# A change to a kernel

A Trainium2 kernel in raw Bass. Each change is traced through the code before it is run; then its result is given, and at the end why.

## The inputs

From the reference program:

~~~python
D_MODEL = 1024
BATCH = 1
SEQ = 128
DEPTH = 1
DEC_BATCH = 1
DEC_SEQ = 512
PAST_LEN = 128
GRID_W = 64
D_SSD = D_MODEL
HEADDIM = 64
N_HEADS = D_SSD // HEADDIM
N_BC_GROUPS = 2
D_STATE = 128
D_CONV = 4
CHUNK = 128
CONV_DIM = D_SSD + 2 * N_BC_GROUPS * D_STATE
D_POOL = D_MODEL
POOL_WINDOWS = (2, 4, 8, 16)
N_POOL_GROUPS = len(POOL_WINDOWS)
POOL_GROUP_W = D_POOL // N_POOL_GROUPS
D_MIX = D_SSD + D_POOL
D_IN_PROJ = D_SSD + CONV_DIM + 2 * N_HEADS + D_POOL
N_EXPERTS = 16
N_EXPERT_GROUPS = 4
EXPERTS_PER_GROUP = N_EXPERTS // N_EXPERT_GROUPS
TOP_K = 2
D_FF_EXPERT = D_MODEL // 2
EPS = 1e-6
kernel_name = "hybrid_ssd_pool_moe_diffusion_step"
F32 = jnp.float32
_drawn_inputs = setup_inputs
def setup_inputs(seed: int = 0) -> dict:
    key = jax.random.key(seed)
    ks = jax.random.split(key, 26)
    def nrm(k, shape, scale):
        return jax.random.normal(k, shape, jnp.float32) * scale
    dt0 = jnp.exp(jax.random.uniform(ks[10], (DEPTH, 2, N_HEADS), jnp.float32)
                  * (math.log(0.1) - math.log(0.001)) + math.log(0.001))
    return {
        "x_prompt": nrm(ks[0], (BATCH, SEQ, D_MODEL), 1.0),
        "x_sample": nrm(ks[1], (DEC_BATCH, DEC_SEQ, D_MODEL), 1.0),
        "state_ssm": nrm(ks[2], (DEC_BATCH, DEPTH, 2, N_HEADS, HEADDIM, D_STATE), 0.1),
        "c": nrm(ks[3], (DEC_BATCH, D_MODEL), 1.0),
        "c_ctx": nrm(ks[4], (D_MODEL,), 1.0),
        "w_ada": nrm(ks[5], (DEPTH, D_MODEL, 6 * D_MODEL), 0.5 * D_MODEL ** -0.5),
        "b_ada": nrm(ks[6], (DEPTH, 6 * D_MODEL), 0.02),
        "norm1_w": 1.0 + nrm(ks[7], (DEPTH, D_MODEL), 0.02),
        "w_in": nrm(ks[8], (DEPTH, D_MODEL, D_IN_PROJ), D_MODEL ** -0.5),
        "conv_w": nrm(ks[9], (DEPTH, D_CONV, CONV_DIM), D_CONV ** -0.5),
        "conv_b": nrm(ks[11], (DEPTH, CONV_DIM), 0.02),
        "dt_bias": dt0 + jnp.log(-jnp.expm1(-dt0)),
        "a_log": jnp.log(jax.random.uniform(ks[12], (DEPTH, 2, N_HEADS), jnp.float32, 1.0, 16.0)),
        "d_skip": 1.0 + nrm(ks[13], (DEPTH, 2, N_HEADS), 0.1),
        "ssd_norm_w": 1.0 + nrm(ks[14], (DEPTH, D_SSD), 0.02),
        "pool_w": nrm(ks[15], (DEPTH, N_POOL_GROUPS, POOL_GROUP_W, POOL_GROUP_W), POOL_GROUP_W ** -0.5),
        "pool_scale": 1.0 + nrm(ks[16], (DEPTH, D_POOL), 0.1),
        "w_out": nrm(ks[17], (DEPTH, D_MIX, D_MODEL), D_MIX ** -0.5),
        "norm2_w": 1.0 + nrm(ks[18], (DEPTH, D_MODEL), 0.02),
        "w_router": nrm(ks[19], (D_MODEL, N_EXPERTS), D_MODEL ** -0.5),
        "router_bias": nrm(ks[20], (N_EXPERTS,), 0.01),
        "w_gate": nrm(ks[21], (DEPTH, N_EXPERTS, D_MODEL, D_FF_EXPERT), D_MODEL ** -0.5),
        "w_up": nrm(ks[22], (DEPTH, N_EXPERTS, D_MODEL, D_FF_EXPERT), D_MODEL ** -0.5),
        "w_down": nrm(ks[23], (DEPTH, N_EXPERTS, D_FF_EXPERT, D_MODEL), D_FF_EXPERT ** -0.5),
        "final_norm_w": 1.0 + nrm(ks[24], (D_MODEL,), 0.02),
    }
def setup_inputs(seed=0):
    import zlib
    import numpy as np
    out = dict(_drawn_inputs(seed))
    spreads = {}
    factors = {'ssd_norm_w': 3.315, 'norm2_w': 2.959, 'final_norm_w': 2.851}
    for name, (base, spread) in spreads.items():
        noise = np.random.default_rng([zlib.crc32(name.encode()), seed]).standard_normal(out[name].shape)
        drawn = base * np.exp(spread * noise) if base else spread * noise
        out[name] = __import__('jax').numpy.asarray(drawn.astype(out[name].dtype))
    for name, factor in factors.items():
        out[name] = (out[name] * factor).astype(out[name].dtype)
    return out
~~~

## The kernel

This version passes the check below. Parts that the changes do not touch are left out, as marked.

~~~python
from contextlib import ExitStack
import numpy as np
import concourse.bass as bass
import concourse.mybir as mybir
from concourse.alu_op_type import AluOpType as ALU
F32 = mybir.dt.float32
BF16 = mybir.dt.bfloat16
I32 = mybir.dt.int32
ACT = mybir.ActivationFunctionType
AX_X = mybir.AxisListType.X
P = 128
D = 1024
KT = D // P
CTX, LAT = 128, 512
TOK = CTX + LAT
NJ = TOK // P
GRID_W = 64
ROWS = LAT // GRID_W
H, HD, N = 16, 64, 128
HG = H // 2
E, EG, EPG = 16, 4, 4
# ... lines 22 to 27 left out
MAX_TILES = 26
SLOTS = MAX_TILES * P
RING = 3
CHUNK = 4096
# ... lines 32 to 41 left out
class Steps:
    def __init__(self, eng, sem):
        self.eng, self.sem, self.n = eng, sem, 0
    def __call__(self, ins):
        self.n += 1
        ins.then_inc(self.sem, 1)
        self.eng.wait_ge(self.sem, self.n)
def trunk_kernel(nc, consts, bconsts, vecs, rows, inv, norm2, fnorm, x, states0, w_ring, w_late, b_late, w_dt, w_pool, w_router,
                 w_exp, y_out, s_out):
    ctx = ExitStack()
    with ctx:
        def sb(name, shape, dt=F32):
            return ctx.enter_context(nc.sbuf_tensor(name, shape, dt))
        def sem(name):
            return ctx.enter_context(nc.semaphore(name))
        ada_rows = nc.dram_tensor("ada_rows", [4, 2, D], F32).ap()
        h2_dram = nc.dram_tensor("h2_dram", [TOK, D], F32).ap()
        slot_out = nc.dram_tensor("slot_out", [SLOTS - P, D], F32).ap()
        ring = sb("ring", [P, RING, CHUNK])
        ex = sb("ex", [P, 12288])
        yT = sb("yT", [P, KT, TOK])
        xs = sb("xs", [P, NJ, D])
# ... lines 64 to 77 left out
        silc = sb("silc", [P, 2 * KT])
# ... lines 79 to 84 left out
        dsum = sb("dsum", [P, H])
# ... lines 86 to 89 left out
        dt_, a_, ncum, ecum, dec, etot, sc0, sc1 = (dts[:, i, :] for i in range(8))
        dtdec = dec
        xt = ex[:, 0:NJ * D].rearrange("p (j d) -> p j d", j=NJ)
        XP = 131 + 515
        xpad = [ex[:, i * XP:(i + 1) * XP] for i in range(2)]
        cacc = [ex[:, 1300 + i * XP:1300 + i * XP + 643] for i in range(2)]
# ... lines 96 to 104 stand in the diff
        xdt = ex[:, 8192:8192 + 2 * D].rearrange("p (i d) -> p i d", i=2)
        xdd = ex[:, 10240:10240 + 2 * D].rearrange("p (i d) -> p i d", i=2)
# ... lines 107 to 111 left out
        adaw = [zf[:, i * 2048:(i + 1) * 2048].rearrange("p (k c) -> p k c", k=4) for i in range(2)]
        acc = [zf[:, 4096:5120], ex[:, 2600:3624]]
# ... lines 114 to 116 left out
        yt = [bf_[:, 640:1152], ex[:, 11776:12288]]
        wbufs = [ex[:, 10240 + i * 512:10240 + (i + 1) * 512].rearrange("p (q t) -> p q t", q=4) for i in range(3)]
        sout = [zf[:, 2048 + d * D:2048 + (d + 1) * D] for d in range(2)]
        split_r = [ex[0:32, 8192 + i * TOK:8192 + (i + 1) * TOK] for i in range(2)]
        mid = zf[0:32, 4096:4416].bitcast(BF16)
        zbuf = [btf[:, i * 512:(i + 1) * 512] for i in range(2)]
        junk_x = uf[:, 0:D]
# ... lines 124 to 130 stand in the diff
        def pooled_banks(i):
            if i < 4:
                return (psb[1][:, 256:384], psb[0][:, :]) if i % 2 == 0 else (psb[7][:, 0:CTX], psb[6][:, :])
            return psb[3 + 2 * (i % 2)][:, 0:CTX], psb[2 + 2 * (i % 2)][:, :]
        psb = [ctx.enter_context(nc.psum_tensor(f"bank{i}", [P, 512], F32)) for i in range(8)]
# ... lines 136 to 141 stand in the diff
        s_ar = sem("ada_rows_product")
        s_g2w = [sem(f"gate2_chunk_{i}_loaded") for i in range(2)]
# ... lines 144 to 148 left out
        s_adr = sem("late_ada_rows_ready")
        s_ada = sem("ada_sums")
        s_accs = sem("ada_partial_sums")
        s_acc = sem("ada_half_summed")
        s_wo3 = sem("last_output_weights_loaded")
        s_yf = sem("gated_outputs_final")
        s_used = sem("ring_chunks_used")
        s_wdt = sem("dt_weights_loaded")
# ... lines 157 to 163 left out
        s_silc = sem("silu_c_ready")
# ... lines 165 to 174 left out
        s_dif = sem("decay_exponents_ready")
# ... lines 176 to 184 left out
        s_pu = sem("windows_pooled")
# ... lines 186 to 191 left out
        s_tabs = sem("decay_tables_split")
        s_g = sem("bc_products")
        s_gs = sem("bc_products_copied")
        s_xdd = sem("x_decayed")
# ... lines 196 to 199 left out
        s_xdt = sem("x_dt_ready")
# ... lines 201 to 203 left out
        s_dg = sem("diagonal_products")
        s_off = sem("state_outputs")
        s_yp = sem("ssd_state_outputs_read")
        s_yc = sem("ssd_outputs_combined")
        s_ys = sem("ssd_squares_summed")
        s_yss = sem("ssd_squares_joined")
        s_ytr = sem("ssd_outputs_transposed")
        s_yT = sem("ssd_outputs_ready")
        s_ads = sem("ada_rows_stored")
        s_rowl = sem("ada_rows_loaded")
        s_row2 = sem("late_rows_loaded")
        s_xr = sem("x_reloaded")
        s_op = sem("output_products")
        s_x1 = sem("residual_ready")
# ... lines 218 to 229 left out
        s_zero = sem("slot_tokens_cleared")
# ... lines 231 to 251 left out
        x1 = xs
        wo = [ring[:, 2, :], ring[:, 0, :], ring[:, 1, :], hf[:, 0:CHUNK]]
        g1row = ex[:, 0:2 * D].rearrange("p (c d) -> p c d", c=2)
        a2row = ex[:, 2 * D:4 * D].rearrange("p (c d) -> p c d", c=2)
        w_g2 = [ex[:, (4 + 4 * i) * D:(8 + 4 * i) * D] for i in range(2)]
# ... lines 257 to 264 left out
        wrt = gtf[:, D:D + P].rearrange("p (k e) -> p k e", e=E)
# ... lines 266 to 274 left out
        ygb = ex[:, 0:2 * NJ * D].rearrange("p (n d) -> p n d", d=D)
        ri = sb("ri", [P, 64], I32)
        idx = sb("idx", [P, 2], I32)
        token_of = sb("token_of", [P, MAX_TILES + 1], I32)
        gate = sb("gate", [P, 2 * NJ])
        dtf = dts[:, :, :].rearrange("p a b -> p (a b)")
        rw_a, rw_b = dtf[:, 0:768], ring[:, 2, :]
        n_sh, n_ex = rw_a[:, 0:80], rw_a[:, 80:160]
        at_pos = zf[:, 2 * D:2 * D + 2 * NJ * P].rearrange("p (i n) -> p i n", n=P)
        in_tile = zf[:, 3328:3328 + 2 * NJ * MAX_TILES].rearrange("p (i n) -> p i n", n=MAX_TILES)
        onehotb = sb("onehotb", [P, NJ * E], BF16)
# ... lines 286 to 288 left out
        def _(sp):
            sp.dma_start(cst[:], consts).then_inc(s_const, 16)
            sp.dma_start(bcst, bconsts).then_inc(s_const, 16)
            sp.dma_start(vec[:], vecs).then_inc(s_const, 16)
            sp.dma_start(row[:], rows.to_broadcast([P, R_ALL])).then_inc(s_const, 16)
            def load_ring(n):
                if n >= RING:
# ... lines 296 to 327 stand in the diff
            sp.dma_start(wo[3], w_ring[NCH]).then_inc(s_wo3, 16)
            sp.wait_ge(s_dg, NJ * HG)
            sp.wait_ge(s_yc, 2 * NJ)
            sp.wait_ge(s_op, 2)
            for i in range(2):
                sp.dma_start(w_g2[i], w_ring[NCH + 1 + i]).then_inc(s_g2w[i], 16)
            sp.wait_ge(s_h2, NJ)
            for c in range(6):
                if c in (2, 4):
                    sp.wait_ge(s_g2p, c // 2)
                sp.dma_start(ex[:, c * 2048:(c + 1) * 2048], w_exp[0, c]).then_inc(s_w_in[c], 16)
            sp.wait_ge(s_rt, 1)
            k_tiles = sp.value_load(ri[0:1, 60:61], min_val=16, max_val=25)
            with sp.Fori(1, k_tiles) as i:
                e = sp.value_load(ri[0:1, bass.ds(i, 1)], min_val=0, max_val=E - 1)
                for c in range(6):
                    if c < FT:
                        sp.wait_ge(s_gu, i * FT + (c + 1 - FT))
                    else:
                        sp.wait_ge(s_dn, i * 2 + (c - FT + 1))
                    sp.dma_start(ex[:, c * 2048:(c + 1) * 2048], w_exp[e, c]).then_inc(s_w_in[c], 16)
            for j in range(NJ):
                sp.wait_ge(s_fo, j + 1)
                sp.dma_start(y_out[j * P:(j + 1) * P, :], fout[j % 2]).then_inc(s_ost[j % 2], 16)
            sp.wait_ge(s_ost[0], 48)
            sp.wait_ge(s_ost[1], 32)
            sp.wait_ge(s_sout, 32)
        @block.tensor
        def _(pe):
# ... lines 357 to 365 stand in the diff
            for m in range(16):
# ... lines 367 to 369 left out
            mm.then_inc(s_ar, 1)
# ... lines 371 to 387 left out
            pe.wait_ge(s_wdt, 16)
            for j in range(NJ):
                for k in range(KT):
                    mm = pe.matmul(psb[1][:, j * 32:(j + 1) * 32], hT[:, k, j * P:(j + 1) * P],
                                   wdt[:, k * 32:(k + 1) * 32], start=(k == 0), stop=(k == KT - 1))
            mm.then_inc(s_dtp, 1)
            def turn_conv(t):
                f = t if t < 2 else t + 2
                pe.wait_ge(s_cs, f + 1)
                if t == 0:
                    pe.wait_ge(s_adr, 6)
# ... lines 399 to 405 left out
            for f in range(20):
                n = 4 + f // 4
                pe.wait_ge(s_ring[n % RING], 16 * (n // RING + 1))
                if f >= 3:
                    pe.wait_ge(s_vr if f - 3 < KT else s_pad, f - 2 if f - 3 < KT else f - 2 - KT)
                w = ring[:, n % RING, :].rearrange("p (k c) -> p k c", k=KT)
# ... lines 412 to 417 left out
                if f % 4 == 3:
                    pe.wait_ge(s_fm, f + 1)
                    pe.sem_inc(s_used, 1)
                if f == 1:
                    pe.wait_ge(s_a, 1)
                    for j in range(NJ):
                        for d, tri in ((0, trif), (1, trib)):
# ... lines 425 to 435 stand in the diff
                                       acc[q % 2][:, c * 512:(c + 1) * 512], start=True, stop=True)
                    mm.then_inc(s_ada, 1)
# ... lines 438 to 443 left out
            def project_z(jg, ks):
                j, g = jg // 2, jg % 2
                w = ring[:, g, :].rearrange("p (k c) -> p k c", k=KT)
                if ks[0] == 0 and jg < 2:
                    pe.wait_ge(s_ring[g], 16 * 4)
# ... lines 449 to 472 left out
            def pool_product(i):
# ... lines 474 to 481 left out
                for lo, hi, o in ((0, CTX, ctx_out), (CTX, TOK, lat_out)):
                    for kk in range(2):
                        mm = pe.matmul(o, gT_pw[:, g, kk, m * P:(m + 1) * P], uT[:, 2 * g + kk, lo:hi],
                                       start=(kk == 0), stop=(kk == 1))
                mm.then_inc(s_pm, 1)
            pe.wait_ge(s_pw, 16)
            pe.wait_ge(s_pu, 8)
            for i in range(4):
                pool_product(i)
            pe.wait_ge(s_tabs, 2)
            for n, (d, j) in enumerate(XDD_ORDER):
                pe.wait_ge(s_xdd, n + 1)
                if j == 0:
                    for i in range(8):
                        mm = pe.matmul(psb[2 + 2 * d + i // 4][:, (i % 4) * P:(i % 4 + 1) * P],
                                       xdd[:, n % 2, i * P:(i + 1) * P],
                                       btok[:, 0, (i // 4) * N:(i // 4 + 1) * N], start=True, stop=True)
                else:
# ... lines 500 to 504 left out
                    for g in range(2):
                        mm = pe.matmul(psb[(6, 0)[n % 2] + g][:, :], btok[:, j, g * N:(g + 1) * N],
                                       xdd[:, n % 2, g * 512:(g + 1) * 512], start=True, stop=True)
# ... lines 508 to 513 left out
            def exponents(i):
                j, hh = i // HG, 2 * (i % HG)
# ... lines 516 to 520 left out
                for d in range(2):
                    c = d * H + hh
                    pe.matmul(o4[:, :, d, :], tabT[d][:, j * P:(j + 1) * P],
                              nstackb[:, c:c + 2].unsqueeze(2).to_broadcast([96, 2, P]), start=False, stop=False,
                              skip_group_check=True)
                for q in range(4):
                    h, d = hh + q // 2, q % 2
                    c = d * H + h
                    mm = pe.matmul(o[:, q * P:(q + 1) * P], stackb[:, c:c + 1].to_broadcast([96, P]),
                                   tabT[d][:, j * P:(j + 1) * P], start=False, stop=True,
                                   skip_group_check=True)
                mm.then_inc(s_e, 1)
            def diagonal(i):
# ... lines 534 to 543 stand in the diff
                        mm = pe.matmul(psb[jg % 2][:, (h % HG) * HD:(h % HG + 1) * HD],
                                       wbuf(i)[:, 2 * q + d, :], xdt[:, d, h * HD:(h + 1) * HD],
                                       start=(d == 0), stop=(d == 1))
                mm.then_inc(s_dg, 1)
# ... lines 548 to 556 left out
            def turn_y(jg):
                pe.wait_ge(s_yc, jg + 1)
                if jg >= 1:
                    pe.wait_ge(s_yT, jg)
                for q in range(4):
                    k = 4 * (jg % 2) + q
                    mm = pe.transpose(psb[7][:, q * P:(q + 1) * P], xs[:, jg // 2, k * P:(k + 1) * P], ident)
                mm.then_inc(s_ytr, 1)
            NS = NJ * HG
            for i in range(NS + 2):
                if i < NS:
                    exponents(i)
                    if i % 4 and i // 4 + 1 < 2 * NJ:
                        project_z(i // 4 + 1, ((), range(0, 3), range(3, 6), range(6, 8))[i % 4])
                        if i // 4 + 1 >= 2 * NJ - 2 and i % 4 == 3:
                            pe.wait_ge(s_z, i // 4 + 2)
                            pe.sem_inc(s_used, 1)
# ... lines 574 to 580 left out
            def project_part(j, hf_, c):
                n = 2 * hf_ + c
                if j == 0:
                    if n == 3:
                        pe.wait_ge(s_wo3, 16)
                    else:
                        pe.wait_ge(s_ring[(11 + n) % RING], 16 * ((11 + n) // RING + 1))
# ... lines 588 to 660 left out
            pe.sem_inc(s_dn, 2)
            with pe.Fori(0, k_tiles) as i:
# ... lines 663 to 676 left out
                for c in range(2):
                    pe.wait_ge(s_w_in[FT + c], i * 16 + 16)
                    w = ex[:, (FT + c) * 2048:(FT + c + 1) * 2048].rearrange("p (k d) -> p k d", k=2)
# ... lines 680 to 687 left out
        def _(act):
# ... lines 689 to 694 left out
            act.activation(silc[:, :], vec[:, V_C:V_C + 16], ACT.Silu).then_inc(s_silc, 1)
# ... lines 696 to 702 left out
            for n in range(4):
                act.wait_ge(s_used, n + 1)
# ... lines 705 to 723 left out
                               bias=vec[:, V_CB + f:V_CB + f + 1]).then_inc(s_cs, 1)
            def store_ada(q):
# ... lines 726 to 735 stand in the diff
                    act.activation(uT[:, f, 0:CTX], psb[q + 1][:, 0:CTX], ACT.Copy)
                    act.activation(uT[:, f, CTX:TOK], psb[q][:, :], ACT.Copy).then_inc(s_vr, 1)
# ... lines 738 to 745 left out
                if f == 2:
                    act.wait_ge(s_dif, 1)
                    act.activation(ecum, ncum, ACT.Exp, scale=-1.0)
                    act.activation(dec, sc0, ACT.Exp)
                    act.activation(etot, sc1, ACT.Exp).then_inc(s_dec, 1)
                if f > KT:
                    silu_conv(f - 1 - KT)
            silu_conv(CONVF - 1)
            act.wait_ge(s_tok, 10)
            act.wait_ge(s_ads, 192)
            for d in range(2):
                act.dma_start(st[:, 0 if d == 0 else 7, :], states0[d]).then_inc(s_st0, 16)
            act.wait_ge(s_g, 1)
            gv = gT[:, :, :, :].rearrange("p j g n -> p (j g n)")
            act.activation(gv[:, 1024:1280], psb[1][:, 0:256], ACT.Copy).then_inc(s_gs, 1)
# ... lines 761 to 782 left out
            def tanh_z(jg):
                act.wait_ge(s_z, jg + 1)
                if jg >= 2:
                    act.wait_ge(s_yc, jg - 1)
                act.activation(zbuf[jg % 2], psb[6][:, :], ACT.Tanh, scale=0.5).then_inc(s_zt, 1)
            def exps(i):
                j, hh = i // HG, 2 * (i % HG)
                act.wait_ge(s_e, i + 1)
                if i >= 3:
                    act.wait_ge(s_dg, i - 2)
                act.activation(wbuf(i)[:, :, :], psb[4 + i % 2][:, :].rearrange("p (q t) -> p q t", q=4),
                               ACT.Exp).then_inc(s_ex, 1)
            def square_y(jg):
                act.wait_ge(s_yc, jg + 1)
                if jg >= 1:
                    act.wait_ge(s_ys, jg)
# ... lines 799 to 807 stand in the diff
            warm(ACT.Sqrt)
# ... lines 809 to 816 left out
            act.dma_start(g1row, ada_rows[0:1].to_broadcast([P, 2, D])).then_inc(s_rowl, 16)
            act.wait_ge(s_yc, 2 * NJ)
            act.dma_start(a2row, ada_rows[2:3].to_broadcast([P, 2, D])).then_inc(s_rowl, 16)
            act.dma_start(b2row, ada_rows[1:2].to_broadcast([P, 2, D])).then_inc(s_row2, 16)
# ... lines 821 to 827 left out
            def exp_logits(part):
                act.wait_ge(s_lm, part + 1)
                lo, hi = (0, (NJ - 2) * E, NJ * E)[part:part + 2]
# ... lines 831 to 843 left out
            act.dma_start(fnrow, fnorm.to_broadcast([P, D])).then_inc(s_fn, 16)
            act.dma_start(g2b, b_late[6:8, :].unsqueeze(0).to_broadcast([2, 2, 512])).then_inc(s_g2b, 16)
# ... lines 846 to 850 left out
            act.dma_start(g2row, ada_rows[3:4].to_broadcast([P, 2, D])).then_inc(s_row2, 16)
# ... lines 852 to 858 left out
            act.sem_inc(s_yo, 2)
            act.sem_inc(s_yst, 16)
            with act.Fori(0, k_tiles) as i:
# ... lines 862 to 870 left out
                act.dma_start(slot_out[bass.ds(i * P, P), :], yo).then_inc(s_yst, 16)
# ... lines 872 to 886 left out
        def _(pool):
# ... lines 888 to 891 left out
            pool.tensor_copy(strictb[:, :], bcst[:, B_STRICT:B_STRICT + P])
# ... lines 893 to 899 stand in the diff
            pool.wait_ge(s_hs, KT)
            pool.wait_ge(s_hc, KT)
# ... lines 902 to 909 stand in the diff
                g = f // 2
# ... lines 911 to 939 left out
                if w // 2 >= ROWS:
# ... lines 941 to 948 left out
                    total = s3.to_broadcast([P, ROWS, GRID_W])
# ... lines 950 to 961 left out
                step(pool.tensor_tensor(m3, total, iv[g][1].rearrange("p (r c) -> p r c", r=ROWS), ALU.mult))
# ... lines 963 to 991 stand in the diff
            pool.wait_ge(s_h2s[1], 32)
# ... lines 993 to 1000 left out
            with pool.Fori(0, k_tiles) as i:
                pool.wait_ge(s_xg, i * 16 + 16)
                pool.sem_inc(s_begun, 1)
# ... lines 1004 to 1006 left out
                pool.sem_inc(s_begun, 1)
                gather()
            pool.wait_ge(s_yst, k_tiles * 16 + 16)
            pool.sem_inc(s_begun, 1)
            pool.wait_ge(s_zero, 16 * (MAX_TILES - 1 - E))
            for j in range(NJ):
                for a in range(2):
                    n = 2 * j + a
                    pool.indirect_dma_start(ygb[:, n, :], None, slot_out,
# ... lines 1016 to 1018 left out
        def _(dve):
            step = Steps(dve, s_dve)
            tt, ts, stt = dve.tensor_tensor, dve.tensor_scalar, dve.scalar_tensor_tensor
# ... lines 1022 to 1024 left out
            for j in range(NJ):
                ts(xt[:, j, :], xt[:, j, :], stat[:, j:j + 1], None, ALU.mult).then_inc(s_xn, 1)
            dve.wait_ge(s_ar, 1)
            tt(modB[:, :], psb[4][:, 0:16], vec[:, V_ADA:V_ADA + 16], ALU.add)
            step(tt(modA[:, :], psb[4][:, 16:32], vec[:, V_ADA + 16:V_ADA + 32], ALU.add))
            stt(modA[:, :], modA[:, :], 1.0, vec[:, V_N1:V_N1 + 16], ALU.add, ALU.mult).then_inc(s_mod, 1)
            dve.wait_ge(s_mod, 1)
            for k in range(KT):
# ... lines 1033 to 1038 stand in the diff
            dve.wait_ge(s_soft, 1)
            step(ts(sc0, dt_, -1.0, None, ALU.mult))
            tt(sc0, sc0, dt_, ALU.max).then_inc(s_soft, 1)
            dve.wait_ge(s_soft, 2)
            step(ts(dt_, dt_, 0.0, None, ALU.max))
            dve.wait_ge(s_soft, 3)
            ts(etot, sc1, 1.0, None, ALU.add).then_inc(s_soft, 1)
            dve.wait_ge(s_soft, 4)
            step(ts(sc0, etot, -1.0, None, ALU.add))
# ... lines 1048 to 1051 left out
            step(tt(sc0, sc0, ncum, ALU.add))
            step(tt(dt_, dt_, sc0, ALU.add))
# ... lines 1054 to 1093 stand in the diff
            dve.tensor_copy(sc1, psb[0][:, 160:320]).then_inc(s_dif, 1)
# ... lines 1095 to 1105 stand in the diff
                dve.tensor_copy(dst[:, 0, :], psb[1][:, 0:P])
                dve.tensor_copy(dst[:, 1:NJ, :], psb[0][:, :].rearrange("p (j n) -> p j n", n=P)).then_inc(s_tok, 1)
            for f in range(CONVF):
                dve.wait_ge(s_pad, f + 1)
                if f >= 2:
                    dve.wait_ge(s_cs, f - 1)
                for q in range(4):
                    wq = vec[:, V_CW + 4 * f + q:V_CW + 4 * f + q + 1]
                    if q == 0:
                        step(ts(cacc[f % 2], xpad[f % 2][:, 0:643], wq, None, ALU.mult))
                    else:
                        ins = stt(cacc[f % 2], xpad[f % 2][:, q:q + 643], wq, cacc[f % 2], ALU.mult, ALU.add)
                        if q < 3:
                            step(ins)
                        else:
                            ins.then_inc(s_conv, 1)
# ... lines 1122 to 1127 left out
            for d in range(2):
                dve.wait_ge(s_tab, d + 1)
                dve.wait_ge(s_g, 1)
                t = tabT[d]
                for lo, hi, src in ((0, CTX, psb[3 + 2 * d][0:32, 0:CTX]), (CTX, TOK, psb[2 + 2 * d][0:32, :])):
                    if d == 0 and lo == 0:
                        dve.wait_ge(s_ads, 192)
                    r1, r2 = split_r[0][:, lo:hi], split_r[1][:, lo:hi]
                    step(dve.tensor_copy(t[0:32, lo:hi], src))
                    step(tt(r1, src, t[0:32, lo:hi], ALU.subtract))
                    step(dve.tensor_copy(mid[:, lo:hi], r1))
                    step(dve.tensor_copy(t[32:64, lo:hi], mid[:, lo:hi]))
                    step(tt(r2, r1, mid[:, lo:hi], ALU.subtract))
                    ins = dve.tensor_copy(t[64:96, lo:hi], r2)
                    if lo == 0:
                        step(ins)
                ins.then_inc(s_tabs, 1)
# ... lines 1145 to 1151 stand in the diff
                d, j = XDD_ORDER[n]
                if j == 0:
# ... lines 1154 to 1158 left out
                c = j * 32 + d * H
                step(tt(heads(st[:, so, :]), heads(st[:, si, :]),
                        etot[:, c:c + H].unsqueeze(2).to_broadcast([P, H, HD]), ALU.mult))
                tt(st[:, so, 0:512], st[:, so, 0:512], psb[b][:, :], ALU.add)
                ins = tt(st[:, so, 512:1024], st[:, so, 512:1024], psb[b + 1][:, :], ALU.add)
                ins.then_inc(s_st, 1)
# ... lines 1165 to 1167 left out
            def decay_scores(i):
                j, hh = i // HG, 2 * (i % HG)
# ... lines 1170 to 1172 left out
                tt(wbuf(i)[:, :, :], wbuf(i)[:, :, :],
                   gT[:, j, hh // HG, :].unsqueeze(1).to_broadcast([P, 4, P]), ALU.mult).then_inc(s_w, 1)
            def silu_z(jg):
                dve.wait_ge(s_zt, jg + 1)
                stt(zbuf[jg % 2], zbuf[jg % 2], 1.0, psb[6][:, :], ALU.add, ALU.mult).then_inc(s_zs, 1)
            def per_head(ap):
                return ap.unsqueeze(2).to_broadcast([P, HG, HD])
            def begin_outputs(jg):
                j, g = jg // 2, jg % 2
                c = j * 32 + g * HG
                ins = tt(heads(yt[0]), heads(xs[:, j, g * 512:(g + 1) * 512]), per_head(dsum[:, g * HG:(g + 1) * HG]), ALU.mult)
                if j:
                    step(ins)
                    dve.wait_ge(s_off, jg - 1)
                    for d in range(2):
                        step(tt(heads(yt[1]), heads(psb[2 + d][:, :]), per_head(ecum[:, c + d * H:c + d * H + HG]),
                                ALU.mult))
                        ins = tt(yt[0], yt[0], yt[1], ALU.add)
                        if d == 0:
                            step(ins)
                ins.then_inc(s_yp, 1)
            def end_outputs(jg):
                j, g = jg // 2, jg % 2
                dve.wait_ge(s_yp, jg + 1)
                dve.wait_ge(s_dg, 4 * (jg + 1))
                step(tt(yt[0], yt[0], psb[jg % 2][:, :], ALU.add))
                dve.wait_ge(s_zs, jg + 1)
                stt(xs[:, j, g * 512:(g + 1) * 512], yt[0], 0.5, zbuf[jg % 2], ALU.mult, ALU.mult).then_inc(s_yc, 1)
                dve.wait_ge(s_yc, jg + 1)
            def copy_y(jg):
                if jg == 0:
                    dve.wait_ge(s_sout, 32)
                dve.wait_ge(s_ytr, jg + 1)
                j, k = jg // 2, 4 * (jg % 2)
# ... lines 1207 to 1215 stand in the diff
                    end_outputs(i // 4 - 1)
                if i % 4 == 3:
# ... lines 1218 to 1222 left out
            tt(stat[:, 5:10].unsqueeze(2), sums[:, :, 0:1], sums[:, :, 1:2], ALU.add).then_inc(s_yss, 1)
# ... lines 1224 to 1234 left out
            def new(*shape):
                n = int(np.prod(shape))
                room[1] += n
                v = room[0][:, room[1] - n:room[1]]
                return v if len(shape) == 1 else v.rearrange("p (a b) -> p a b", b=shape[1])
            def over(ap, n):
                return ap.unsqueeze(2).to_broadcast([P, ap.shape[1], n])
            def across(ap, n):
                return ap.unsqueeze(1).to_broadcast([P, n, ap.shape[1]])
# ... lines 1244 to 1247 left out
            chosen, weight, norm = [new(NJ, E), new(NJ, E)], [new(NJ), new(NJ)], new(NJ)
            scratch_from = room[1]
            def choose(j0, j1):
                nj = j1 - j0
                room[1] = scratch_from
                def je(ap):
                    return ap[:, j0 * E:j1 * E].rearrange("p (j e) -> p j e", e=E)
# ... lines 1255 to 1258 left out
                tt(je(n_sh), logits, over(top, E), ALU.subtract).then_inc(s_lm, 1)
                dve.wait_ge(s_le, 2 if j0 else 1)
                probs, sel, tot = new(nj, E), new(nj, E), new(nj)
                total(tot, je(n_ex))
                step(dve.reciprocal(tot, tot))
                step(tt(probs, je(n_ex), over(tot, E), ALU.mult))
                step(tt(sel, probs, across(row[:, R_RB:R_RB + E], nj), ALU.add))
# ... lines 1266 to 1298 left out
            for j in range(NJ):
# ... lines 1300 to 1302 left out
                for hf_ in range(2):
                    cols = slice(hf_ * 512, (hf_ + 1) * 512)
# ... lines 1305 to 1311 left out
                    tt(x1[:, j, cols], x1[:, j, cols], x1t, ALU.add).then_inc(s_x1, 1)
# ... lines 1313 to 1357 left out
            dve.sem_inc(s_pos, 1)
# ... lines 1359 to 1366 left out
            dve.tensor_copy(token_of[:, 0:MAX_TILES], psb[5][:, 0:MAX_TILES]).then_inc(s_rt, 1)
            dve.wait_ge(s_rt, 1)
            k_tiles = dve.value_load(ri[0:1, 60:61], min_val=16, max_val=25)
            dve.sem_inc(s_ac, 2)
# ... lines 1371 to 1393 left out
            def final_norm(j):
# ... lines 1395 to 1399 left out
                stt(fout[j % 2], x1[:, j, :], r, fnrow, ALU.mult, ALU.mult).then_inc(s_fo, 1)
# ... lines 1401 to 1405 left out
def layout(a):
# ... lines 1407 to 1425 left out
    def cols(v, n):
# ... lines 1427 to 1454 left out
    w_dt = w_in[:, v0 - 32:v0].reshape(KT, P, 32).transpose(1, 0, 2).reshape(P, KT * 32)
# ... lines 1456 to 1477 left out
    for name, shape in _OUTS.items():
# ... lines 1479 to 1483 left out
~~~

## The check

Each version is built for the chip and then run in the instruction-level simulator with its race detector on. The run must end, and the outputs must be finite and agree with the reference within bounds. A version can fail by a data race, a semaphore race, a deadlock, NaN or inf, wrong values, a read of memory that it has not written, or a refusal by the build. The simulator fills memory that was never written with NaN and refuses most reads of bytes that still belong to an earlier tile.

## Change 1, to the kernel above

~~~diff
--- before.py
+++ after.py
@@ -96,9 +96,9 @@
         xsT = [ex[:, 2600 + i * TOK:2600 + (i + 1) * TOK] for i in range(2)]
         pa, pb_, pc = (ex[:, 3900 + i * 960:3900 + (i + 1) * 960] for i in range(3))
         arow = ex[0:2, 5120:5120 + 2048]
-        brow = ex[0:1, 6784:6784 + 512]
+        brow = xs[0:1, 0:3, :].rearrange("p a n -> p (a n)")
+        orow = [xs[0:1, 3 + i, :] for i in range(2)]
         n2row = ex[0:1, 7296:7296 + D]
-        orow = ex[0:1, 8320:8320 + D]
         invb = ex[:, 12288 - INV_ALL:12288]
         wdt = gT[:, 0, :, :].rearrange("p a b -> p (a b)")
         st = ex[:, 0:8 * D].rearrange("p (i d) -> p i d", i=8)
@@ -124,7 +124,7 @@
         junk_y = btf[:, 1024:1280].bitcast(BF16)
         junk_1 = dts[:, :, :].rearrange("p a b -> p (a b)")[:, 768:1280].bitcast(BF16)
         junk_z = zf[:, 2 * D:3 * D]
-        zero_f = xs[:, 0, :]
+        zero_f = ex[:, 3900:3900 + D]
         MASK4 = maskb[:, :, :].unsqueeze(1).to_broadcast([P, 2, 2, P])
         def wbuf(i):
             return wbufs[i % 3]
@@ -136,6 +136,7 @@
         s_const = sem("constants_loaded")
         s_x = sem("x_loaded")
         s_ring = [sem(f"ring_{i}_loaded") for i in range(RING)]
+        s_half = sem("ring_0_first_half_loaded")
         s_adaw = [sem(f"ada_half_{i}_loaded") for i in range(2)]
         s_brow = sem("ada_bias_loaded")
         s_n2 = sem("norm2_row_loaded")
@@ -296,32 +297,34 @@
                     sp.wait_ge(s_used, n - RING + 1)
                 sp.dma_start(ring[:, n % RING, :], w_ring[n]).then_inc(s_ring[n % RING], 16)
             load_ring(0)
+            sp.dma_start(wdt, w_dt).then_inc(s_wdt, 16)
+            load_ring(1)
+            sp.dma_start(n2row, norm2).then_inc(s_n2, 16)
+            sp.dma_start(brow, b_late[0:6, :].rearrange("(o q) n -> o (q n)", o=1)).then_inc(s_brow, 16)
             for j in range(NJ):
                 sp.dma_start(xt[:, j, :], x[j * P:(j + 1) * P, :]).then_inc(s_x, 16)
             def load_ada(u):
                 if u >= 2:
                     sp.wait_ge(s_acc, u - 1)
                 sp.dma_start(adaw[u % 2], w_late[u].rearrange("p (k c) -> p k c", k=4)).then_inc(s_adaw[u % 2], 16)
-                if u % 2 == 1 and u >= 3 or u == 0:
-                    q = (u - 1) // 2 if u else 0
-                    if q >= 1:
-                        sp.wait_ge(s_adr, q)
-                    else:
-                        sp.wait_ge(s_ar, 1)
-                    sp.dma_start(brow, b_late[q:q + 1, :]).then_inc(s_brow, 16)
-            for n in range(1, 4):
-                load_ring(n)
-            sp.dma_start(wdt, w_dt).then_inc(s_wdt, 16)
-            for n in (4, 5):
-                load_ring(n)
-            sp.dma_start(n2row, norm2).then_inc(s_n2, 16)
+            load_ring(2)
+            sp.wait_ge(s_used, 1)
+            sp.dma_start(ring[:, 0, 0:2048], w_ring[3, :, 0:2048]).then_inc(s_half, 16)
+            sp.dma_start(ring[:, 0, 2048:CHUNK], w_ring[3, :, 2048:CHUNK]).then_inc(s_ring[0], 16)
+            load_ring(4)
+            load_ada(0)
+            load_ada(1)
             sp.dma_start(invb, inv.to_broadcast([P, INV_ALL])).then_inc(s_inv, 16)
+            for u in (2, 3):
+                load_ada(u)
+            load_ring(5)
+            for u in range(4, 8):
+                load_ada(u)
             load_ring(6)
-            for u in range(10):
+            for u in range(8, 11):
                 load_ada(u)
             load_ring(7)
-            for u in (10, 11):
-                load_ada(u)
+            load_ada(11)
             for n in range(8, NCH):
                 load_ring(n)
             sp.wait_ge(s_z, 2 * NJ)
@@ -357,9 +360,12 @@
             pe.wait_ge(s_silc, 1)
             pe.wait_ge(s_const, 64)
             for n in range(4):
-                pe.wait_ge(s_ring[n % RING], 16 * (n // RING + 1))
+                if n < 3:
+                    pe.wait_ge(s_ring[n], 16)
                 w = ring[:, n % RING, :].rearrange("p (k c) -> p k c", k=KT)
                 for k in range(KT):
+                    if n == 3 and k % 4 == 0:
+                        pe.wait_ge(s_ring[0] if k else s_half, 32 if k else 16)
                     mm = pe.matmul(psb[n][0:2, :], silc[:, 2 * k:2 * k + 2], w[:, k, :],
                                    start=(k == 0), stop=(k == KT - 1))
                 mm.then_inc(s_used, 1)
@@ -425,11 +431,12 @@
                             c = j * 32 + d * H
                             pe.matmul(psb[0][:, c:c + H], tri, a_[:, c:c + H], start=True, stop=True)
                     pe.matmul(psb[0][:, 160:320], ones, a_, start=True, stop=True).then_inc(s_cum, 1)
-                    pe.wait_ge(s_dif, 1)
-                if 2 <= f < 8:
-                    q = f - 2
+                if f in (2, 3, 4, 5, 6, 8):
+                    q = min(f - 2, 5)
                     pe.wait_ge(s_acc, 2 * (q + 1))
-                    if q >= 1:
+                    if q == 0:
+                        pe.wait_ge(s_dif, 1)
+                    else:
                         pe.wait_ge(s_adr, q)
                     for c in range(2):
                         mm = pe.matmul(psb[c][0:1, :], ones[:, 0:1],
@@ -534,10 +541,10 @@
                 j, hh = i // HG, 2 * (i % HG)
                 jg = 2 * j + hh // HG
                 pe.wait_ge(s_w, i + 1)
-                if hh == 0:
-                    pe.wait_ge(s_xdt, j + 1)
-                if hh % HG == 0 and jg >= 2:
-                    pe.wait_ge(s_yc, jg - 1)
+                if hh % HG == 0:
+                    pe.wait_ge(s_xdt, jg + 1)
+                    if jg >= 2:
+                        pe.wait_ge(s_yc, jg - 1)
                 for q in range(2):
                     h = hh + q
                     for d in range(2):
@@ -726,10 +733,10 @@
                 act.wait_ge(s_adr, q + 1)
                 for c in range(2):
                     act.dma_start(ada_rows[q // 2, c:c + 1, (q % 2) * 512:(q % 2 + 1) * 512],
-                                  orow[:, c * 512:(c + 1) * 512]).then_inc(s_ads, 16)
+                                  orow[q % 2][:, c * 512:(c + 1) * 512]).then_inc(s_ads, 16)
             for f in range(20):
-                if 3 <= f < 9:
-                    store_ada(f - 3)
+                if 5 <= f < 11:
+                    store_ada(f - 5)
                 act.wait_ge(s_fm, f + 1)
                 q = 2 + 2 * (f % 3)
                 if f < KT:
@@ -799,9 +806,9 @@
                 act.activation(junk_y, xs[:, jg // 2, (jg % 2) * 512:(jg % 2 + 1) * 512], ACT.Square,
                                accum_out=stat[:, 16 + jg:17 + jg]).then_inc(s_ys, 1)
             for i in range(NJ * HG):
-                exps(i)
                 if i % 4 == 0:
                     tanh_z(i // 4)
+                exps(i)
                 if i % 4 == 3 and i >= 4:
                     square_y(i // 4 - 1)
             square_y(2 * NJ - 1)
@@ -893,7 +900,6 @@
             pool.tensor_copy(onesb[:, :], ones)
             pool.tensor_copy(stackb[:, :], bcst[0:96, B_STACK:B_STACK + 32])
             pool.tensor_scalar(nstackb[:, :], bcst[0:96, B_STACK:B_STACK + 32], -1.0, None, ALU.mult)
-            pool.memset(zero_f, 0.0)
             pool.memset(eps_col[:, :], EPS)
             pool.tensor_tensor(dsum[:, :], row[:, R_DSK:R_DSK + H], row[:, R_DSK + H:R_DSK + 2 * H],
                                ALU.add).then_inc(s_cast, 1)
@@ -902,8 +908,6 @@
             pool.memset(xpad[0], 0.0)
             pool.memset(xpad[1], 0.0).then_inc(s_cast, 1)
             pool.wait_ge(s_cast, 1)
-            for t in range(E, MAX_TILES - 1):
-                pool.dma_start(slot_out[t * P:(t + 1) * P, :], zero_f).then_inc(s_zero, 16)
             pool.wait_ge(s_inv, 16)
             iv = [(invb[:, g * TOK:g * TOK + CTX], invb[:, g * TOK + CTX:(g + 1) * TOK]) for g in range(4)]
             for f in range(8):
@@ -963,29 +967,33 @@
                 pool.tensor_tensor(uT[:, f, CTX:TOK].rearrange("p (r c) -> p r c", r=ROWS), m3, vg,
                                    ALU.subtract).then_inc(s_pu, 1)
                 pool.wait_ge(s_pu, f + 1)
+            step(pool.memset(zero_f, 0.0))
+            for t in range(E, MAX_TILES - 1):
+                pool.dma_start(slot_out[t * P:(t + 1) * P, :], zero_f).then_inc(s_zero, 16)
             pool.wait_ge(s_adr, 6)
             pool.dma_start(gT_pw, w_pool.rearrange("p (g k m) -> p g k m", g=4, k=2)).then_inc(s_pw, 16)
-            def scaled(out, j, factors):
+            def scaled(out, x_, factors):
                 return pool.tensor_tensor(out.rearrange("p (h d) -> p h d", d=HD),
-                                          xs[:, j, :].rearrange("p (h d) -> p h d", d=HD),
-                                          factors.unsqueeze(2).to_broadcast([P, H, HD]), ALU.mult)
+                                          x_.rearrange("p (h d) -> p h d", d=HD),
+                                          factors.unsqueeze(2).to_broadcast([P, factors.shape[1], HD]), ALU.mult)
             pool.wait_ge(s_tok, 10)
             pool.wait_ge(s_dtd, 1)
             for n, (d, j) in enumerate(XDD_ORDER):
                 if n >= 2:
                     pool.wait_ge(s_sp, n - 1)
                 c = j * 32 + d * H
-                scaled(xdd[:, n % 2, :], j, dtdec[:, c:c + H]).then_inc(s_xdd, 1)
-            for j in range(NJ):
-                if j == 0:
-                    pool.wait_ge(s_tabs, 2)
-                    pool.wait_ge(s_adr, 6)
-                    pool.wait_ge(s_ads, 192)
-                else:
-                    pool.wait_ge(s_dg, j * HG)
+                scaled(xdd[:, n % 2, :], xs[:, j, :], dtdec[:, c:c + H]).then_inc(s_xdd, 1)
+            pool.wait_ge(s_tabs, 2)
+            pool.wait_ge(s_adr, 6)
+            pool.wait_ge(s_ads, 192)
+            for jg in range(2 * NJ):
+                j, g = jg // 2, jg % 2
+                if jg >= 2:
+                    pool.wait_ge(s_dg, 4 * (jg - 1))
                 for d in range(2):
-                    c = j * 32 + d * H
-                    ins = scaled(xdt[:, d, :], j, dt_[:, c:c + H])
+                    c = j * 32 + d * H + g * HG
+                    cols = slice(g * 512, (g + 1) * 512)
+                    ins = scaled(xdt[:, d, cols], xs[:, j, cols], dt_[:, c:c + HG])
                 ins.then_inc(s_xdt, 1)
             pool.wait_ge(s_rt, 1)
             pool.wait_ge(s_h2s[0], 48)
@@ -1033,6 +1041,26 @@
                 dve.wait_ge(s_xtr, k + 1)
                 ts(hT[:, k, 0:CTX], psb[3 + 2 * (k % 3)][:, 0:CTX], modA[:, 2 * k:2 * k + 1], modB[:, 2 * k:2 * k + 1],
                    ALU.mult, ALU.add).then_inc(s_hc, 1)
+            def ada_half(u):
+                q = u // 2
+                if u % 2 == 0 and q >= 2:
+                    dve.wait_ge(s_ada, q - 1)
+                dve.wait_ge(s_adaw[u % 2], 16 * (u // 2 + 1))
+                for kk in range(4):
+                    k = 4 * (u % 2) + kk
+                    for c in range(2):
+                        a = acc[q % 2][:, c * 512:(c + 1) * 512]
+                        w, s_c = adaw[u % 2][:, kk, :], silc[:, 2 * k + c:2 * k + c + 1]
+                        if k:
+                            dve.wait_ge(s_accs, 16 * q + 2 * k + c - 1)
+                            ins = stt(a, w, s_c, a, ALU.mult, ALU.add)
+                        else:
+                            ins = ts(a, w, s_c, None, ALU.mult)
+                        ins.then_inc(s_accs, 1)
+                dve.wait_ge(s_accs, 16 * q + 8 * (u % 2) + 8)
+                dve.sem_inc(s_acc, 1)
+            dve.wait_ge(s_silc, 1)
+            ada_half(0)
             dve.wait_ge(s_dtp, 1)
             step(tt(dt_.rearrange("p (j h) -> p j h", j=NJ), psb[1][:, 0:160].rearrange("p (j h) -> p j h", j=NJ),
                     row[:, R_DTB:R_DTB + 32].unsqueeze(1).to_broadcast([P, NJ, 32]), ALU.add))
@@ -1054,40 +1082,21 @@
             step(tt(a_.rearrange("p (j h) -> p j h", j=NJ), dt_.rearrange("p (j h) -> p j h", j=NJ),
                     nega[:, :].unsqueeze(1).to_broadcast([P, NJ, 32]), ALU.mult))
             ts(a_, a_, -1.0, None, ALU.mult).then_inc(s_a, 1)
-            def ada_half(u):
-                q = u // 2
-                if u % 2 == 0 and q >= 2:
-                    dve.wait_ge(s_ada, q - 1)
-                dve.wait_ge(s_adaw[u % 2], 16 * (u // 2 + 1))
-                for kk in range(4):
-                    k = 4 * (u % 2) + kk
-                    for c in range(2):
-                        a = acc[q % 2][:, c * 512:(c + 1) * 512]
-                        w, s_c = adaw[u % 2][:, kk, :], silc[:, 2 * k + c:2 * k + c + 1]
-                        if k:
-                            dve.wait_ge(s_accs, 16 * q + 2 * k + c - 1)
-                            ins = stt(a, w, s_c, a, ALU.mult, ALU.add)
-                        else:
-                            ins = ts(a, w, s_c, None, ALU.mult)
-                        ins.then_inc(s_accs, 1)
-                dve.wait_ge(s_accs, 16 * q + 8 * (u % 2) + 8)
-                dve.sem_inc(s_acc, 1)
             def ada_rows_out(q):
                 dve.wait_ge(s_ada, q + 1)
-                dve.wait_ge(s_brow, 16 * (q + 1))
-                if q >= 1:
-                    dve.wait_ge(s_ads, 32 * q)
+                dve.wait_ge(s_brow, 16)
+                if q >= 2:
+                    dve.wait_ge(s_ads, 32 * (q - 1))
                 for c in range(2):
-                    o = orow[:, c * 512:(c + 1) * 512]
-                    ins = tt(o, psb[c][0:1, :], brow, ALU.add)
+                    o = orow[q % 2][:, c * 512:(c + 1) * 512]
+                    ins = tt(o, psb[c][0:1, :], brow[:, q * 512:(q + 1) * 512], ALU.add)
                     if q // 2 == 2:
                         step(ins)
                         dve.wait_ge(s_n2, 16)
                         ins = stt(o, o, 1.0, n2row[:, (q % 2) * 512:(q % 2 + 1) * 512], ALU.add, ALU.mult)
                 ins.then_inc(s_adr, 1)
-            dve.wait_ge(s_silc, 1)
-            ada_half(0)
             ada_half(1)
+            ada_half(2)
             dve.wait_ge(s_cum, 1)
             step(ts(ncum, psb[0][:, 0:160], -1.0, None, ALU.mult))
             tt(sc0, psb[0][:, 160:320], ncum, ALU.add)
@@ -1095,11 +1104,12 @@
             dve.wait_ge(s_dec, 1)
             tt(dtdec, dt_, dec, ALU.mult).then_inc(s_dtd, 1)
             for q in range(1, 6):
-                ada_half(2 * q)
+                if q >= 2:
+                    ada_half(2 * q)
+                ada_half(2 * q + 1)
                 ada_rows_out(q - 1)
-                ada_half(2 * q + 1)
             ada_rows_out(5)
-            dve.wait_ge(s_zero, 16 * (MAX_TILES - 1 - E))
+            dve.wait_ge(s_ads, 192)
             def token_major(t):
                 dve.wait_ge(s_ttr, t + 1)
                 dst = btok[:, :, t * N:(t + 1) * N] if t < 2 else xs[:, :, (t - 2) * P:(t - 1) * P]
@@ -1145,7 +1155,7 @@
                 dve.wait_ge(s_tabs, d + 1)
             dve.wait_ge(s_dec, 1)
             dve.wait_ge(s_st0, 32)
-            dve.wait_ge(s_pu, 8)
+            dve.wait_ge(s_zero, 16 * (MAX_TILES - 1 - E))
             def heads(ap):
                 return ap.rearrange("p (h d) -> p h d", d=HD)
             def state(n):
@@ -1207,9 +1217,10 @@
                 tt(yT[:, k:k + 4, j * P:(j + 1) * P], psb[7][:, :].rearrange("p (k t) -> p k t", k=4),
                    vec[:, V_SN + k:V_SN + k + 4].unsqueeze(2).to_broadcast([P, 4, P]), ALU.mult).then_inc(s_yT, 1)
             for i in range(NJ * HG):
+                if i % 4 == 0:
+                    silu_z(i // 4)
                 decay_scores(i)
                 if i % 4 == 0:
-                    silu_z(i // 4)
                     if i >= 8:
                         copy_y(i // 4 - 2)
                 if i % 4 == 1 and i >= 4:
~~~

### Trace

1. Hunks in order.
   - `brow` moves to `xs[0:1, 0:3, :]`, and `orow` becomes two rows, `xs` slots 3 and 4.
   - `zero_f` moves to `ex[:, 3900:4924]`.
   - `s_half` is new.
   - The SP load order is rewritten: ring chunk 3 comes in halves, and the bias comes in one load.
   - PE waits on `s_half` for n = 3. The ada sums run at f = 2, 3, 4, 5, 6, 8.
   - `diagonal` waits on `s_xdt` per `jg`.
   - `store_ada` uses `orow[q % 2]` and moves from f = 3..8 to f = 5..10.
   - `tanh_z` and `silu_z` move ahead of `exps` and `decay_scores`.
   - The Pool zero fill and its stores move after the pooling loop, and `xdt` is produced per half.
   - DVE: `ada_half` moves up, `ada_rows_out` waits on `s_ads` one row later, and a wait for `s_ads` 192 replaces the `s_zero` wait before `token_major`. The `s_zero` wait replaces the `s_pu` wait before the state updates.

2. New row buffers. `b_late[0:6]` flattened is 6 × 512 = 3072 values, and `xs[0:1, 0:3, :]` is 3 × 1024, so the shapes match. Row q reads `brow[:, q * 512:(q + 1) * 512]` after `s_brow` reaches 16, which only this one load raises. `orow` holds 1024 values in each of slots 3 and 4, below NJ = 5. `token_major` later overwrites `xs`, but only after `dve.wait_ge(s_ads, 192)`. That count is 12 stores × 16, and each store follows its `s_adr`, so all reads of both rows are over. This closes.

3. Ring halves. PE at n = 3 reads k = 0..3 after `s_half` 16, which is columns 0:2048 and exactly the first piece. At k = 4 it waits `s_ring[0]` 32, raised by chunk 0 and the second piece. Both pieces follow `sp.wait_ge(s_used, 1)`, so chunk 0 has been consumed. Chunk 6 makes 48 and waits `s_used` 4. This closes.

4. Can the new SP order block?
   - `load_ada(2)` and `load_ada(3)` need `s_acc` 1 and 2, and chunk 5 follows them.
   - PE at f = 2 needs `s_acc` 2 and `s_dif`. DVE gives half 0, then `s_a`, half 1, half 2 and `s_dif`. The half 2 weights need `s_acc` 1 only.
   - Chunk 6 follows ada loads up to u = 7, which need `s_acc` 6. Half 4 needs `s_ada` 1 from f = 2. PE at f = 4 needs chunk 5, already issued.
   - `load_ada(8..10)` need `s_acc` 7 to 9. Half 8 needs `s_ada` 3 from f = 4.
   - Chunk 7 needs `s_used` 5, raised at f = 3.
   - `load_ada(11)` needs `s_acc` 10. Half 10 waits `s_ada` 4 from f = 5.
   - PE at f = 8 needs `s_acc` 12, and half 11 needs nothing later than f = 6.
   The loads and sums alone do not block.

5. Two row buffers on one semaphore. `ada_rows_out(2)` reuses `orow[0]` and waits `s_ads` 32. Before the change the wait for row q was 32 × q, the total of every store that could have been issued. Now `s_adr` is already 2 at this point, so ACT at f = 6 may have issued both stores of row 1. Then four DMAs share `s_ads`, and 32 can come partly from row 1. The Trainium skill's page on DMA says completion is not FIFO per issuing engine and asks for one semaphore per in-flight slot. No printed line on ACT waits for row 0's stores before row 1's. This is a possible semaphore race; whether it is met depends on ACT having reached f = 6 by then.

6. Moved stores against the conv pipeline. Is every store issued before something waits on all of them? ACT runs `if 5 <= f < 11: store_ada(f - 5)` at the head of trip f, and `if f > KT: silu_conv(f - 1 - KT)` at its tail, with KT = 8.
   - f = 5: `store_ada(0)`.
   - f = 8: `store_ada(3)`; 8 > 8 is false, so no `silu_conv`.
   - f = 9: `store_ada(4)`, then at the tail `silu_conv(0)`.
   - f = 10: `store_ada(5)`, then `silu_conv(1)`.
   So the last two stores stand after `silu_conv(0)` in ACT's stream. The old range ended with `store_ada(5)` at f = 8, ahead of every `silu_conv`.

7. What does `silu_conv(0)` need? Its opening lines are left out. Its printed tail adds the conv bias at index f and raises `s_cs`. DVE paces its two `cacc` buffers by `s_cs`: at f >= 2 it does `dve.wait_ge(s_cs, f - 1)`. DVE's conv raises `s_conv` at the fourth tap. The activation is therefore the consumer of `cacc[0]`, and it has to follow the first `s_conv`. If it did not, it would read `cacc` before the convolution.

8. Where does DVE raise that first `s_conv`? Its order is `ada_rows_out(5)`, then `dve.wait_ge(s_ads, 192)`, then the `def token_major`, then `for f in range(CONVF)` with the conv instructions. The wait is at the level of the DVE body, not inside `token_major`, so it precedes conv f = 0. Before `store_ada(5)`, at most rows 0 to 4 are stored, which gives 5 × 32 = 160. The wait for 192 cannot pass.

9. The cycle: ACT in trip 9 waits for `s_conv` 1. DVE waits for `s_ads` 192 before conv 0. The missing 32 belong to `store_ada(5)`, which ACT issues in trip 10. No other printed instruction raises `s_ads`. Can `ada_rows_out(5)` itself be reached? It waits `s_ads` 128, given by rows 0 to 3 at f <= 8, and `s_ada` 6 from PE at f = 8. It is reached, so DVE then stands at 192. The loop closes on every schedule.

10. Zero fill. `zero_f` at 3900:4924 lies in `pa` and the start of `pb_`, which Pool itself uses. It is filled after the last `s_pu` wait. `step` waits for the memset before the nine stores. `st` covers `ex[:, 0:8192]`; DVE's state updates wait `s_zero` 144, which is 9 × 16. Against ACT's load of `states0`, st slot 0 is columns 0:1024 and slot 7 is 7168:8192, so neither meets 3900:4924. This closes.

11. `xdt` halves. `s_xdt` rises once per jg, and `diagonal` waits `jg + 1`. Production for jg >= 2 waits `s_dg` 4 × (jg − 1): jg = 2 waits 4, the four products of jg 0 with the same columns; jg = 9 waits 32, through jg 7. Factors `dt_[:, c:c + HG]` are 8 wide for 512 columns, as `factors.shape[1]` gives. This closes.

12. Swapped gating. `tanh_z(jg)` before `exps` needs `s_z` jg + 1, whose products PE issues during the previous group of four. `silu_z` needs `s_zt`. For i = 4, `project_z(1, ...)` is issued at i = 1..3, before `exponents(4)`. No new cycle appears in the printed order.

13. Weighing. The `s_ads` reuse in step 5 is possible and depends on overlap. The cycle of step 9 holds whatever the timing: ACT's `silu_conv(0)` stands before the last row's stores, while DVE needs those stores before the convolution it feeds. The one unprinted link is the opening wait of `silu_conv`, which its data dependence requires. The forecast is a deadlock, with the shared semaphore as the second candidate.

Verdict before the run: it deadlocks (chance of passing: 4 in 100).

### Result

The version failed with a semaphore race.

~~~text
SemaphoreRace: Activation (I-2219) increments semaphore 181:ada_rows_stored from 32 to 48 and is not ordered after DVE (I-3380)'s wait for it >= 32, which can be met by Activation (I-2213) (incremented it to 16), Activation (I-2214) (incremented it to 32) and also by Activation (I-2214) (incremented it to 32) and this update: on hardware the wait may pass after either.
~~~

## Trying a fix

Step 5 found it: DVE's wait for `s_ads` 32 can be met by ACT's I-2219, row 1's first store. Each row's stores can be made to follow the previous row's landing; an ACT wait supplies this. Steps 6 to 9 leave a cycle, cured by putting the 192 wait at the first `xs` overwrite.

~~~diff
--- before.py
+++ after.py
@@ -732,4 +732,6 @@
             def store_ada(q):
                 act.wait_ge(s_adr, q + 1)
+                if q:
+                    act.wait_ge(s_ads, 32 * q)
                 for c in range(2):
                     act.dma_start(ada_rows[q // 2, c:c + 1, (q % 2) * 512:(q % 2 + 1) * 512],
@@ -1110,7 +1112,8 @@
                 ada_rows_out(q - 1)
             ada_rows_out(5)
-            dve.wait_ge(s_ads, 192)
             def token_major(t):
                 dve.wait_ge(s_ttr, t + 1)
+                if t == 2:
+                    dve.wait_ge(s_ads, 192)
                 dst = btok[:, :, t * N:(t + 1) * N] if t < 2 else xs[:, :, (t - 2) * P:(t - 1) * P]
                 dve.tensor_copy(dst[:, 0, :], psb[1][:, 0:P])
~~~

ACT now sees 32 × q before row q's stores, so every increment past a counted total follows that total. `token_major(2)` comes after five `silu_conv` calls, by which time ACT has issued row 5's stores, and `btok` needs no such wait. Both row buffers remain. The risk is a left-out access that relied on the early 192 wait, or a second fault in the moved fills and loads; neither shows in the printed lines. Chance of passing: 77 in 100.

The patched version passed the check.

The run confirms that both edits together pass: no semaphore race is reported and the run ends. It was not run on a chip. The patch cures the shared count, since ACT's wait for 32 × q puts row q's stores after the counted ones. It gives up the overlap of one row's stores with the next row's; both `orow` buffers stay. Two parity semaphores would keep that overlap. The moved 192 wait was not tested alone, so the cycle it removes is not proven by a run.

## Why change 1 failed

The rule that decides the case: when DMAs share one semaphore, a DMA's increment that a `>=` wait does not count must be ordered after the wait, or after the increments that the wait counts. The message reports that row 1's first store is not ordered after the wait, and no printed line orders it after row 0's increments.

Before the change one `orow` was used and the wait was `32 * q`, the total of every store issuable by then.

The second fault was not shown by a run. Its rule is that an engine may not wait for a total whose last increments another engine issues only after work that needs the waiter's later output.

A chip could be harmed by the first fault: the DMA page of the Trainium skill says two DMAs in flight on one semaphore can fill each other's count, seen on trn2 as stale data. Here `orow[0]` could be overwritten while row 0 is still being read (not run).

The trace in hindsight. Step 5 had the reported fault, down to the value 32 and row 1's stores. Step 13 went wrong in its ranking: it put the cycle first as one that "holds whatever the timing" and called the reuse dependent on overlap. The wait in `ada_rows_out(2)` stands well before `dve.wait_ge(s_ads, 192)` in DVE's stream, so a missing order there is met before any stall at 192. Step 5 also made the race depend on ACT having reached f = 6 by then; the message objects to the missing order.

The cycle of steps 6 to 9 is a likely second fault, not run alone, and it rests on the left-out opening of `silu_conv`. The patched version does not have it. The wait moved into `token_major` at t == 2, after `s_ttr` 3, and PE's `pe.wait_ge(s_cs, f + 1)` with f = 4 puts five `silu_conv` calls before it, so ACT is past issuing `store_ada(5)`.

To carry over. When a buffer with one semaphore is doubled and the wait is relaxed by one round, check whether the next round's DMAs may add to that semaphore before the wait without being ordered after the counted increments; such a wait can be met by the wrong stores. When two faults are found in one engine's stream, as here in DVE's, rank first the one whose instruction stands earlier in it, if the other engine's part in that fault (here ACT's row 1 stores) also runs before the later fault is met.
